# A change to a kernel

A Trainium2 kernel in Tile. Each change is traced through the code before it is run; then its result is given, and at the end why.

## The inputs

From the reference program:

~~~python
D_MODEL = 1024
BATCH = 1
SEQ = 512
DEPTH = 2
HEAD_DIM = 64
MOBA_HEADS = D_MODEL // (2 * HEAD_DIM)
MOBA_BLOCK = 256
MOBA_TOPK = 3
NSA_HEADS = D_MODEL // (2 * HEAD_DIM)
NSA_KV_GROUPS = 2
NSA_HEADS_PER_GROUP = NSA_HEADS // NSA_KV_GROUPS
NSA_CMP_BLOCK = 32
NSA_CMP_STRIDE = 16
NSA_CMP_HIDDEN = 256
NSA_SLC_BLOCK = 64
NSA_TOPN = 16
NSA_WINDOW = 512
NSA_FORCE_SCORE = 1e6
FOX_HEADS = D_MODEL // HEAD_DIM
D_FF = 4 * D_MODEL
REL_BUCKETS = 32
REL_MAX_DISTANCE = 1024
QUERY_BLOCK = 128
SEQ_ALIGN = MOBA_BLOCK
RMS_EPS = 1e-5
NEG_INF = -1e30
MOBA_W = MOBA_HEADS * HEAD_DIM
NSA_W = NSA_HEADS * HEAD_DIM
NSA_KV_W = NSA_KV_GROUPS * HEAD_DIM
EVEN_SPLITS = (MOBA_W, MOBA_W, MOBA_W, NSA_W) + (NSA_KV_W,) * 6 + (3 * NSA_HEADS,)
EVEN_IN = sum(EVEN_SPLITS)
FOX_W = FOX_HEADS * HEAD_DIM
ODD_SPLITS = (FOX_W, FOX_W, FOX_W, FOX_HEADS)
ODD_IN = sum(ODD_SPLITS)
N_BIAS_HEADS = MOBA_HEADS + NSA_HEADS
kernel_name = 'moba_nsa_fox_hybrid_trunk'
def setup_inputs(seed: int = 0) -> dict:
    key = jax.random.key(seed)
    ks = jax.random.split(key, 20)
    f32 = jnp.float32
    def nrm(k, shape, scale):
        return jax.random.normal(k, shape, f32) * scale
    n_even = (DEPTH + 1) // 2
    n_odd = DEPTH // 2
    cmp_in = NSA_CMP_BLOCK * HEAD_DIM
    return {
        'x': nrm(ks[0], (BATCH, SEQ, D_MODEL), 1.0),
        'rel_bias': nrm(ks[1], (REL_BUCKETS, N_BIAS_HEADS), 0.5),
        'mix_norm': 1.0 + nrm(ks[2], (DEPTH, D_MODEL), 0.02),
        'mlp_norm': 1.0 + nrm(ks[3], (DEPTH, D_MODEL), 0.02),
        'even_w_in': nrm(ks[4], (n_even, D_MODEL, EVEN_IN), D_MODEL ** -0.5),
        'even_w_out': nrm(ks[5], (n_even, MOBA_W + NSA_W, D_MODEL), (MOBA_W + NSA_W) ** -0.5),
        'cmp_pos_k': nrm(ks[6], (n_even, NSA_CMP_BLOCK, HEAD_DIM), 0.2),
        'cmp_pos_v': nrm(ks[7], (n_even, NSA_CMP_BLOCK, HEAD_DIM), 0.2),
        'cmp_k_w1': nrm(ks[8], (n_even, cmp_in, NSA_CMP_HIDDEN), cmp_in ** -0.5),
        'cmp_k_w2': nrm(ks[9], (n_even, NSA_CMP_HIDDEN, HEAD_DIM), NSA_CMP_HIDDEN ** -0.5),
        'cmp_v_w1': nrm(ks[10], (n_even, cmp_in, NSA_CMP_HIDDEN), cmp_in ** -0.5),
        'cmp_v_w2': nrm(ks[11], (n_even, NSA_CMP_HIDDEN, HEAD_DIM), NSA_CMP_HIDDEN ** -0.5),
        'odd_w_in': nrm(ks[12], (n_odd, D_MODEL, ODD_IN), D_MODEL ** -0.5),
        'odd_b_forget': 3.0 + nrm(ks[13], (n_odd, FOX_HEADS), 0.5),
        'odd_w_out': nrm(ks[14], (n_odd, FOX_W, D_MODEL), FOX_W ** -0.5),
        'mlp_w1': nrm(ks[15], (DEPTH, D_MODEL, D_FF), D_MODEL ** -0.5),
        'mlp_w2': nrm(ks[16], (DEPTH, D_FF, D_MODEL), D_FF ** -0.5),
        'final_norm': 1.0 + nrm(ks[17], (D_MODEL,), 0.02),
    }
def setup_inputs(seed=0):
    import zlib
    import numpy as np
    out = dict(_drawn_inputs(seed))
    spreads = {}
    factors = {'mix_norm': 5.896, 'cmp_pos_k': 8.0, 'final_norm': 2.875}
    for name, (base, spread) in spreads.items():
        noise = np.random.default_rng([zlib.crc32(name.encode()), seed]).standard_normal(out[name].shape)
        drawn = base * np.exp(spread * noise) if base else spread * noise
        out[name] = __import__('jax').numpy.asarray(drawn.astype(out[name].dtype))
    for name, factor in factors.items():
        out[name] = (out[name] * factor).astype(out[name].dtype)
    return out
~~~

## The kernel

This version passes the check below. Parts that the changes do not touch are left out, as marked.

~~~python
from contextlib import ExitStack
import concourse.bass as bass
import concourse.tile as tile
from concourse import mybir
from concourse.masks import make_identity
F32 = mybir.dt.float32
FR = mybir.dt.float32r
I32 = mybir.dt.int32
F16 = mybir.dt.float16
AF = mybir.ActivationFunctionType
ALU = mybir.AluOpType
AX = mybir.AxisListType
P = 128
S = 512
D = 1024
NT = S // P
KD = D // P
# ... lines 18 to 22 left out
ROOT_BITS = 0x5F3759DF
RSQRT_BITS = 0x5F3759DF - (1 << 22) - (1 << 31)
SEG = [0, 128, 384, 768]
P_UP = 32768.0
V_UP = 32768.0
PTW = 1280
BANKS = [(0, [(0, 0)]), (512, [(1, 0), (3, 384)]), (1024, [(2, 0)])]
PTOFF = {0: 0, 1: 512, 3: 896, 2: 1024}
BUCKET_START = list(range(16)) + [16, 21, 27, 35, 46, 59, 77, 99, 128, 166, 216, 280, 363, 470]
W_RAW = 1024
MIX0_LOW = "DDDDDDDDDDDDPDPDPDPPPDDDPPPDPDPPPPDDDDDDPDDDDPDPPPPDDDPPDPDD"
# ... lines 34 to 41 stand in the diff
        self.n = 0
        self.pieces = 0
        self.phase = "D"
        self.wout = {}
        e = ctx.enter_context
        PS = bass.MemoryType.PSUM
        self.const = e(tc.tile_pool(name="const", bufs=1))
        self.sm = e(tc.tile_pool(name="sm", bufs=8))
        self.vh = e(tc.tile_pool(name="vh", bufs=4))
        self.xtp = e(tc.tile_pool(name="xtp", bufs=1))
        self.raw = e(tc.tile_pool(name="raw", bufs=5))
        self.whl = e(tc.tile_pool(name="whl", bufs=3))
        self.ps = e(tc.tile_pool(name="ps", bufs=2, space=PS))
# ... lines 55 to 59 left out
    def nm(self, s):
        self.n += 1
        return f"{s}_{self.n}"
    def psum(self, tag):
        return self.ps.tile([P, 512], F32, tag=tag, name=self.nm(tag))
    def split(self, srcs, shape, pool):
# ... lines 66 to 68 left out
        raw = self.raw.tile([P, W_RAW], F32, tag="raw", name=self.nm("raw"))
        rv = raw[:, :n].rearrange("p (a b) -> p a b", a=a)
        for c0, c1, src in srcs:
            self.last_load = nc.sync.dma_start(rv[:, :, c0:c1], src)
        def parts(squares=None):
            hl = (pool or self.whl).tile([P, 2, W_RAW], FR, tag="whl", name=self.nm("whl"))
            nc.scalar.activation(hl[:, 0, :n], raw[:, :n], AF.Copy)
            if squares is not None:
                c, scratch, out = squares
                scratch = scratch[:, :n].rearrange("p (a b) -> p a b", a=a)
                nc.scalar.activation(scratch[:, :, :c], rv[:, :, :c], AF.Square, accum_out=out)
            eng = nc.gpsimd if self.phase[self.pieces % len(self.phase)] == "P" else nc.vector
            self.pieces += 1
            eng.tensor_tensor(hl[:, 1, :n], raw[:, :n], hl[:, 0, :n].bitcast(F32), op=ALU.subtract)
            hv = hl[:, :, :n].rearrange("p t (a b) -> p t a b", a=a)
            return [(hv[:, 0, i], hv[:, 1, i]) for i in range(a)]
        return parts
    def load_cols(self, w, ranges):
# ... lines 87 to 90 left out
        for k0 in range(0, v.shape[1], step):
            k1 = min(k0 + step, v.shape[1])
# ... lines 93 to 100 left out
    def rows(self, w, r0, n, pool=None):
        out = []
        for k in range(n):
            v = w[r0 + k * P:r0 + (k + 1) * P, :].rearrange("(k p) c -> p k c", p=P)
            out += self.split([(0, D, v)], (1, D), pool)()
        return out
    def mm3(self, ps, ahl, bhl, first, last):
        mm = self.nc.tensor.matmul
        mm(ps, ahl[0], bhl[0], start=first, stop=False)
        mm(ps, ahl[0], bhl[1], start=False, stop=False)
        self.mm_last = mm(ps, ahl[1], bhl[0], start=False, stop=last)
    def proj_t(self, ps, w, c0, x, halves=False, part=None):
# ... lines 113 to 125 left out
    def inv_rms(self, h, cuts, sq_out):
        nc = self.nc
        st = self.sm.tile([P, 8], F32, tag="nrm", name=self.nm("nrm"))
# ... lines 129 to 135 left out
        nc.vector.tensor_scalar(y.bitcast(I32), m.bitcast(I32), 1, None, op0=ALU.logical_shift_right)
        nc.vector.tensor_scalar(y.bitcast(I32), y.bitcast(I32), -1, RSQRT_BITS, op0=ALU.mult, op1=ALU.add)
        for _ in range(3):
# ... lines 139 to 143 left out
        v.tensor_scalar(y.bitcast(I32), m.bitcast(I32), 1, None, op0=ALU.logical_shift_right)
        v.tensor_scalar(y.bitcast(I32), y.bitcast(I32), -1, RSQRT_BITS, op0=ALU.mult, op1=ALU.add)
        for _ in range(3):
# ... lines 147 to 153 left out
    def first_tokens(self, xs, small, pos_t, st, row, calls, n, dump, spill, zero):
# ... lines 155 to 162 left out
        ssq, y, m, u, ny = (st[:, i] for i in range(5))
        diag = small[:, 384:]
        gain = st[:, 5:7].rearrange("p a b -> p (a b)")
# ... lines 166 to 170 left out
        wc, made, pts = [], [], {}
        def low(i, eng):
            hl, raw, w, a = made[i]
            pin(eng.tensor_tensor(hl[:, 1, :w], raw[:, :w], hl[:, 0, :w].bitcast(F32), op=ALU.subtract))
        def high(i, cut=0):
            hl = self.whl.tile([P, 2, W_RAW], FR, tag="whl", name=self.nm("whl"))
            raw, w, a = calls[i]
# ... lines 178 to 180 left out
            hv = hl[:, :, :w].rearrange("p t (a b) -> p t a b", a=a)
# ... lines 182 to 187 left out
        part = lambda v, t, k: v[:, k, t * P:(t + 1) * P]
# ... lines 189 to 223 left out
        by = lambda term, ks: [(term, k) for k in ks]
# ... lines 225 to 251 left out
        for t in range(1, NT):
# ... lines 253 to 269 left out
            if t < NT - 1:
                c = len(terms_t)
                for j, (b, e) in enumerate(((0, c - 15), (c - 15, c - 6))):
# ... lines 273 to 279 left out
        def finish():
            for i in range(NT):
                nc.gpsimd.tensor_scalar(diag[:, i * P:(i + 1) * P], self.ident, y[:, i:i + 1], 1.0, op0=ALU.mult, op1=ALU.mult)
            pr = self.psum("s")
            mm_(pr, self.ones, diag[:, :S], start=True, stop=True)
            nc.scalar.activation(row, pr, AF.Copy)
            pp = self.psum("pt")
# ... lines 287 to 290 left out
        for t in range(NT):
# ... lines 292 to 294 left out
    def row_tile(self, row, name):
        g = self.raw.tile([P, W_RAW], F32, tag="raw", name=self.nm(name))[:, :D]
        self.bcast_row(g, row)
        return g
    def norm_t16(self, hs, g, gain, pool):
        nc = self.nc
        v = nc.vector
# ... lines 302 to 320 stand in the diff
                    k = 4 * j + i
                    nc.tensor.transpose(pt[:, i * P:(i + 1) * P], xn[:, k * P:(k + 1) * P], self.ident)
                pv = pt.rearrange("p (k c) -> p k c", k=4)
                dh, dl = (x[:, i, 4 * j:4 * j + 4, t * P:(t + 1) * P] for i in range(2))
                self.x_act = nc.scalar.activation(dh, pv, AF.Copy)
                self.x_dve = v.tensor_tensor(dl, pv, dh, op=ALU.subtract)
        def short():
            v.tensor_scalar(m, ssq[:, :NT], 0.5 / D, 0.5 * RMS_EPS, op0=ALU.mult, op1=ALU.add)
            self.newton(m, y, u)
            v.reciprocal(near, near)
            v.tensor_tensor(y, y, near, op=ALU.mult)
# ... lines 332 to 334 left out
    def scales16(self, squares, out, tag, behind=None):
        nc = self.nc
        n = squares.shape[1]
        ps = self.psum(tag)
        with self.tc.issue_after(behind.ins) if behind else ExitStack():
            nc.tensor.matmul(ps[:, :n], self.ones, squares, start=True, stop=True)
        y = out[:, 0]
        def step(after):
            with self.tc.issue_after(after.ins):
                nc.vector.tensor_copy(y, ps[:, :n])
                nc.vector.tensor_scalar(y.bitcast(I32), y.bitcast(I32), 1, None, op0=ALU.logical_shift_right)
# ... lines 346 to 359 stand in the diff
        out = []
        for f, (raw, t) in enumerate(zip(raws, tiles)):
            y = scale[:, 0, f:f + 1]
            nc.scalar.activation(t[:, 0], raw, AF.Copy, scale=y)
            nc.vector.scalar_tensor_tensor(t[:, 1], raw, y, t[:, 0], op0=ALU.mult, op1=ALU.subtract)
            out.append([[t[:, i, P * k:P * k + P] for i in range(2)] for k in range(KD)])
        return out
    def up_tiles(self, s):
        if s % 2:
# ... lines 369 to 386 stand in the diff
        xlo = self.xtp.tile([P, KD, S], FR, tag="xlo", name=self.nm("xlo"))
        for t in range(NT):
            xn = self.raw.tile([P, W_RAW], F32, tag="raw", name=self.nm("xn"))
            if plain:
                for c in (slice(0, D // 2), slice(D // 2, D)):
                    nc.vector.tensor_tensor(xn[:, c], hs[t][:, c], g[:, c], op=ALU.mult)
            else:
                self.norm(hs[t], xn, g)
            for j in range(2):
                pt = self.psum("pt")
                for i in range(4):
                    k = 4 * j + i
                    nc.tensor.transpose(pt[:, i * P:(i + 1) * P], xn[:, k * P:(k + 1) * P], self.ident)
# ... lines 400 to 402 left out
                self.x_act = nc.scalar.activation(dh, pv, AF.Copy)
                self.x_dve = nc.vector.tensor_tensor(dl, pv, dh.bitcast(F32), op=ALU.subtract)
        return xhi, xlo
    def sub(self, out, ps, hi, scale=None):
        if scale is None:
            self.sub_last = self.nc.vector.tensor_tensor(out, ps, hi.bitcast(F32), op=ALU.subtract)
        else:
            self.nc.vector.scalar_tensor_tensor(out, ps, scale, hi.bitcast(F32), op0=ALU.mult, op1=ALU.subtract)
    def round(self, out, src):
        self.nc.gpsimd.tensor_scalar(out, src, 1.0, 1.0, op0=ALU.mult, op1=ALU.mult)
    def softmax(self, passes, band, gate):
        nc = self.nc
        pt = self.pP.tile([P, PTW], F32, tag="P", name=self.nm("P"))
        st = self.sm.tile([P, 3, 4], F32, tag="sst", name=self.nm("sst"))
        for qi in range(NT):
            w = P * (qi + 1)
            ps = self.psum("s")
            for i, (q, k) in enumerate(passes):
                nc.tensor.matmul(ps[:, :w], q[:, qi * P:(qi + 1) * P], k[:, :w],
                                 start=i == 0, stop=i == len(passes) - 1)
            seg = pt[:, SEG[qi]:SEG[qi] + w]
            mn, sm, r = (st[:, a, qi:qi + 1] for a in range(3))
            nc.vector.tensor_tensor_reduce(seg, ps[:, :w], band[:, S - w:S], 1.0, 3e38, ALU.add, ALU.min, mn)
            nc.scalar.activation(seg, seg, AF.Exp, bias=mn, scale=-1.0, accum_out=sm)
            nc.vector.reciprocal(r, sm)
            nc.gpsimd.tensor_scalar(seg, seg, r, 1.0 if gate is None else gate[:, qi:qi + 1], op0=ALU.mult, op1=ALU.mult)
        return pt
    def transpose_p(self, p):
        nc = self.nc
        hi = self.pPT.tile([P, PTW], FR, tag="PTh", name=self.nm("PTh"))
        lo = self.pPT.tile([P, PTW], FR, tag="PTl", name=self.nm("PTl"))
        for off, js in BANKS:
            pt = self.psum("pt")
            w = 0
            for j, c in js:
                for qi in range(j, NT):
                    a = SEG[qi] + j * P
                    b = c + (qi - j) * P
                    nc.tensor.transpose(pt[:, b:b + P], p[:, a:a + P], self.ident)
                    w = max(w, b + P)
            nc.scalar.activation(hi[:, off:off + w], pt[:, :w], AF.Copy)
            nc.vector.tensor_tensor(lo[:, off:off + w], pt[:, :w], hi[:, off:off + w].bitcast(F32), op=ALU.subtract)
        return hi, lo
    def softmax_t(self, passes, band):
        nc = self.nc
        pt = self.pP.tile([P, PTW], F32, tag="P", name=self.nm("P"))
        st = self.sm.tile([P, 3, 4], F32, tag="sst", name=self.nm("sst"))
        hl = self.pHL.tile([P, 2, PTW], F16, tag="HL", name=self.nm("HL"))
        for qi in (3, 2, 1, 0):
# ... lines 452 to 459 stand in the diff
            self.p_act = nc.scalar.activation(seg, seg, AF.Exp, bias=mn, scale=-1.0, accum_out=sm)
        nc.vector.reciprocal(st[:, 2], st[:, 1])
        nc.vector.tensor_tensor(st[:, 2], st[:, 2], self.p_up, op=ALU.mult)
        blocks = lambda v, off, n, step: v[:, off:].rearrange("p (j c) -> p j c", c=P)[:, 0:step * (n - 1) + 1:step, :]
        for qi in (1, 0):
            seg = pt[:, SEG[qi]:SEG[qi] + P * (qi + 1)]
            nc.gpsimd.tensor_scalar(seg, seg, st[:, 2, qi:qi + 1], 1.0, op0=ALU.mult, op1=ALU.mult)
        for a, off, n in ((0, 0, 2), (2 * P, PTOFF[1], 1)):
            seg = pt[:, a:a + n * P]
            h, l = (hl[:, i, off:off + n * P] for i in range(2))
            self.p_act = nc.scalar.activation(h, seg, AF.Copy)
            self.p_low = nc.gpsimd.tensor_tensor(l, seg, h, op=ALU.subtract)
        for qi in (3, 2):
            r = st[:, 2, qi:qi + 1]
            for j0, n, off in ((0, 3, qi * P), (3, 1, PTOFF[3]))[:qi - 1]:
                seg = blocks(pt, SEG[qi] + j0 * P, n, 1)
                h, l = (blocks(hl[:, i], off, n, 3) for i in range(2))
                self.p_act = nc.scalar.activation(h, seg, AF.Copy, scale=r)
                self.v_last = nc.vector.scalar_tensor_tensor(l, seg, r, h, op0=ALU.mult, op1=ALU.subtract)
        t = self.pHT.tile([P, 2 * PTW // P, P], F16, tag="HT", name=self.nm("HT"))
# ... lines 480 to 487 left out
    def value_scale(self, squares, gain, out):
        nc = self.nc
        n = squares.shape[1]
        ps = self.psum("s")
        nc.tensor.matmul(ps[:, :n], self.ones, squares, start=True, stop=True)
        y, u = out[:, 0:1], out[:, 1:2]
        nc.vector.tensor_reduce(u, ps[:, :n], axis=AX.X, op=ALU.add)
        nc.vector.tensor_scalar(y.bitcast(I32), u.bitcast(I32), 1, None, op0=ALU.logical_shift_right)
        nc.vector.tensor_scalar(y.bitcast(I32), y.bitcast(I32), -1, 0x5F3759DF, op0=ALU.mult, op1=ALU.add)
        nc.vector.tensor_tensor(y, y, gain, op=ALU.mult)
        nc.vector.reciprocal(u, y)
        nc.vector.tensor_scalar(u, u, 1.0 / P_UP, None, op0=ALU.mult)
    def pv(self, po, pt, vs, first, last, after=None):
        def mm(*args, **kw):
            nonlocal after
            i = self.nc.tensor.matmul(*args, **kw)
            if after is not None:
                self.tc.add_manual_dep(i.ins, after.ins.name, mybir.DependencyInfo(
                    mybir.DependencyClass.Sync, mybir.DependencyReason.DATA), reason="turned by then")
                after = None
            return i
        js = [0, 1, 3, 2]
        for i, j in enumerate(js):
# ... lines 511 to 513 left out
            self.pv_last = mm(po[:, j * P:], vs[j], pt[1][:, o:o + w], start=False, stop=last and i == 3)
    def pv_pair(self, po, ts, vs, after):
        tv = [t.rearrange("p (a b) c -> p a (b c)", a=2) for t in ts]
        for i, j in enumerate([0, 1, 3, 2]):
            w = S - j * P
            o = PTOFF[j]
            for n, (x, y) in enumerate(((0, 0), (1, 0), (0, 1))):
                for a in range(2):
                    ins = self.nc.tensor.matmul(po[HD * a:HD * a + HD, j * P:], vs[a][j][:, y], tv[a][:, x, o:o + w],
                                                start=i == 0 and n == 0, stop=i == 3 and n == 2)
                    self.pv_last = ins
                    if i == n == a == 0:
                        self.tc.add_manual_dep(ins.ins, after.ins.name, mybir.DependencyInfo(
                            mybir.DependencyClass.Sync, mybir.DependencyReason.DATA), reason="turned by then")
    def split_pair(self, po, scale):
        hl = self.pO.tile([P, 2, S], FR, tag="O", name=self.nm("O"))
        self.nc.scalar.activation(hl[:, 0], po, AF.Copy, scale=scale)
        self.sub(hl[:, 1], po, hl[:, 0], scale)
        return hl
    def combine(self, po, o, lower, scale=None):
        a, b = (slice(0, HD), slice(HD, P)) if lower else (slice(HD, P), slice(0, HD))
        if scale is None:
            self.nc.scalar.activation(o[a], po[b], AF.Copy)
            self.v_last = self.nc.vector.tensor_tensor(o[a], po[a], o[a], op=ALU.add)
        else:
            self.nc.scalar.activation(o[a], po[b], AF.Copy, scale=scale[b])
            self.nc.vector.scalar_tensor_tensor(o[a], po[a], scale[a], o[a], op0=ALU.mult, op1=ALU.add)
    def split_o(self, o):
        hl = self.pO.tile([P, 2, S], FR, tag="O", name=self.nm("O"))
# ... lines 543 to 564 stand in the diff
        nc.sync.dma_start(rb, I["rel_bias"])
        tb = pool.tile([33, 16], F32, tag="tb", name="tb")
        with self.tc.issue_after(self.after_lo.ins):
            nc.vector.memset(tb, -NEG)
            nc.vector.tensor_scalar(tb[0:32], rb, -1.0, None, op0=ALU.mult)
        eh = pool.tile([33, 640], F32, name="onehot")
        nc.sync.dma_start(eh, I["bucket_onehot"])
        vb = pool.tile([16, 640], F32, name="vb")
        for a, b in ((0, 512), (512, 640)):
            ps = self.psum("s")
# ... lines 575 to 591 left out
    def stack_q(self, ps, r):
        o = slice(HD, P) if r.start == 0 else slice(0, HD)
        qs = self.pQ.tile([P, S], FR, tag="QS", name=self.nm("QS"))
        self.nc.scalar.activation(qs[r], ps[r], AF.Copy, scale=-SCALE)
        self.sub(qs[o], ps[r], qs[r], -SCALE)
        return qs
    def stack_k(self, ps, r):
        o = slice(HD, P) if r.start == 0 else slice(0, HD)
        ks = self.pK.tile([P, S], FR, tag="KS", name=self.nm("KS"))
        self.nc.scalar.activation(ks[r], ps[r], AF.Copy)
        self.round(ks[o], ks[r].bitcast(F32))
        return ks
    def stack_kl(self, ps, r, ks):
        o = slice(HD, P) if r.start == 0 else slice(0, HD)
        kl = self.pL.tile([P, S], FR, tag="KL", name=self.nm("KL"))
# ... lines 607 to 611 left out
    def mixer0(self):
        self.phase, self.pieces = MIX0_LOW, 0
        nc, I, tc = self.nc, self.I, self.tc
        w = I["even_w_in"][0]
        wo = I["even_w_out"][0]
        lo, hi = slice(0, HD), slice(HD, P)
        with ExitStack() as cx:
# ... lines 619 to 632 left out
            def load_v(k0, k1):
                raw = self.raw.tile([P, W_RAW], F32, tag="raw", name=self.nm("raw"))
# ... lines 635 to 640 left out
            small = self.pP.tile([P, PTW], F32, tag="P", name="small")
            dump = [self.pP.tile([P, PTW], F32, tag="P", name=f"dump{i}")[:, :D] for i in range(2)]
# ... lines 643 to 651 left out
            hs = xs
# ... lines 653 to 658 left out
            st = a1.tile([P, 7, NT], F32, name="rms")
# ... lines 660 to 699 left out
            with tc.tile_pool(name="cmp", bufs=1) as cp:
                blocks, hid, wcmp, rgs = {}, {}, {}, {}
                def cmp_w(c):
                    raw = self.raw.tile([P, W_RAW], F32, tag="raw", name=self.nm("raw"))
# ... lines 704 to 710 left out
                def cmp_in(c):
                    wc = [tuple(v[:, P * k:P * k + P] for v in wcmp[c]) for k in range(KD)]
# ... lines 713 to 731 left out
                for s in MIX0_CMP.split():
                    op, arg = s[0], int(s[1:] or 0)
# ... lines 734 to 753 left out
                    elif op == "h":
                        c, part = divmod(arg, 10)
                        if part == 0:
                            hid[c] = self.psum("o")
                        self.compress_hidden(hid[c], blocks[c], c, part)
                    elif op == "a":
                        hid[arg] = self.compress_act(hid[arg], arg, cp)
                    else:
                        self.compress_out((hid[0], hid[1]), cp, kcc, vcs)
            nc.vector.tensor_scalar(gates, gates, 1.0, None, op0=ALU.add)
# ... lines 764 to 769 left out
            def nsa_pair(g, i, qs, ptc):
                o = o2.tile([P, S], F32, tag="o", name=self.nm("o"))
                for jj, r in enumerate((lo, hi)):
                    j = 2 * i + jj
                    head = 4 * g + j
                    with self.prio():
                        b = self.band(8 + head)
                        po = self.psum("o")
                        nc.tensor.matmul(po, vcf[g][j], ptc[0], start=True, stop=False)
                        nc.tensor.matmul(po, vcf[g][j], ptc[1], start=False, stop=False)
                        for bi in range(2):
# ... lines 781 to 783 left out
                            self.pv(po, pt, [self.flat(vn[t][:, 2 * bi + g]) for t in range(NT)], False, bi == 1)
                        self.combine(po, o, jj == 0)
                return self.split_o(o)
            def moba_pair(i, qs, ks, kls):
                o = o2.tile([P, S], F32, tag="o", name=self.nm("o"))
                for j, r in enumerate((lo, hi)):
                    head = 2 * i + j
                    with self.prio():
                        b = self.band(head)
                        p = self.softmax([(qs[j], ks[j]), (qs[j], kls[j])], b, None)
                        pt = self.transpose_p(p)
                        po = self.psum("o")
                        self.pv(po, pt, [self.flat(vm[t][:, head]) for t in range(NT)], True, True)
                        self.combine(po, o, j == 0)
                return self.split_o(o)
# ... lines 799 to 804 stand in the diff
                elif op == "c":
                    g = int(arg)
                    ck[g] = self.cmp_probs(g, q[g], kcc, gates, valid, b1, cbs.pop(g, None) or self.cmp_bands(g))
# ... lines 808 to 817 stand in the diff
                    g, i = divmod(int(arg), 2)
                    o[4 + int(arg)] = nsa_pair(g, i, q[g], ck[g])
# ... lines 820 to 826 stand in the diff
    def prio(self):
        return self.tc.high_priority(offset=400)
    def compress_blocks(self, rg, c, cp):
        nc, I = self.nc, self.I
        pT = self.pos[c]
        NB = 31
        W = 16 * 2 * NB
        rf = self.pP.tile([P, PTW], F32, tag="P", name=self.nm("rf"))
        rhl = [self.pPT.tile([P, PTW], FR, tag=tg, name=self.nm("rhl")) for tg in ("PTh", "PTl")]
        V = 8 * 4 * NB
        rv = rf[:, :W].rearrange("p (c g n) -> p c g n", c=16, g=2)
        for hh in range(2):
            for g in range(2):
                pb = pT[:, 8 * hh:8 * hh + 8].rearrange("p (c o) -> p c o", o=1).to_broadcast([P, 8, NB])
                nc.vector.tensor_tensor(rv[:, 8 * hh:8 * hh + 8, g, :], rg[:, :, g, hh:hh + NB], pb, op=ALU.add)
        for hh, t in enumerate(rhl):
# ... lines 843 to 846 left out
            nc.vector.tensor_tensor(tv[:, :, 1], src, tv[:, :, 0].bitcast(F32), op=ALU.subtract)
        return rhl
    def compress_hidden(self, ps, blocks, c, part):
        w1 = self.I["cmp_k_w1" if c == 0 else "cmp_v_w1"][0]
        mm = self.nc.tensor.matmul
        wc = self.cols(w1[512 * part:512 * (part + 1), :], [(0, 256)])
        for k in range(4):
            cc = 4 * part + k
            a = blocks[cc // 8][:, cc % 8 * 124:cc % 8 * 124 + P]
            mm(ps[:, :256], a, wc[k][0], start=cc == 0, stop=False)
            mm(ps[:, :256], a, wc[k][1], start=False, stop=cc == 15)
    def compress_act(self, ps, c, cp):
        nc = self.nc
        sg = cp.tile([124, 256], F32, tag="sg", name=self.nm("sg"))
        nc.scalar.activation(sg, ps[:124, :256], AF.Copy)
        hp = self.psum("pt")
# ... lines 863 to 866 left out
        nc.scalar.activation(z, pv[:, :, 62:124], AF.Copy)
        nc.vector.tensor_tensor(z, pv[:, :, :62], z, op=ALU.add)
        nc.scalar.activation(e, z, AF.Exp, scale=-1.0)
# ... lines 870 to 874 left out
    def compress_out(self, hps, cp, kcc, vcs):
        nc, I = self.nc, self.I
        hk, hv = hps
        w2 = []
        for c, nm in enumerate(("cmp_k_w2", "cmp_v_w2")):
# ... lines 880 to 909 left out
    def cmp_bands(self, g, pool=None):
        nc = self.nc
        cb = self.pP.tile([P, PTW], F32, tag="P", name=self.nm("cb"))[:, :S].rearrange("p (q h n) -> p q h n", q=4, h=4)
        nc.gpsimd.memset(cb, -NEG)
        bands = [self.band(8 + 4 * g + j, pool, tag) for j, tag in enumerate(("band0", "band1", "rg1", "rg0"))] if pool else [None] * 4
        for j, b in enumerate(bands):
            b = b or self.band(8 + 4 * g + j)
            for qi in range(NT):
                n = 8 * qi + 7
                c0 = 415 - 128 * qi
                nc.gpsimd.tensor_copy(cb[:, qi, j, :n], b[:, c0:c0 + 16 * (n - 1) + 1:16])
        return cb
    def cmp_probs(self, g, qs, kcc, gates, valid, b1, cb):
        nc = self.nc
        ps2 = [self.psum("s") for _ in range(2)]
        for qi in range(NT):
# ... lines 926 to 936 left out
        st = b1.tile([P, 2, 16], F32, tag="cst", name=self.nm("cst"))
# ... lines 938 to 941 left out
        nc.scalar.activation(cbf, cbf, AF.Exp, scale=-1.0)
# ... lines 943 to 950 left out
        for qi in range(NT):
# ... lines 952 to 957 left out
    def mlp(self, layer, hs, final=None):
        self.phase, self.pieces = MLP_LOW, 0
        nc, I = self.nc, self.I
        w1, w2 = I["mlp_w1"][layer], I["mlp_w2"][layer]
        with ExitStack() as cx:
            pool = lambda name, bufs: cx.enter_context(self.tc.tile_pool(name=f"{name}{layer}", bufs=bufs))
            m3 = pool("mlpr", 2)
# ... lines 965 to 975 left out
            def load(s, pool, tag, behind):
                tiles = self.up_tiles(s)
# ... lines 978 to 981 left out
            def up_split(s, scale, after):
                raws, tiles = loaded.pop(s)
                sc, step = scale
                step(after)
                ready[s] = self.up_split(raws, sc, tiles), sc
            gain = ready[0][1][:, :, 4:5]
# ... lines 988 to 990 left out
            after = self.x_act, self.x_dve
# ... lines 992 to 994 left out
            scale = {}
# ... lines 996 to 1026 left out
            def parts(src):
# ... lines 1028 to 1047 left out
            def weights(s):
                q = {}
                for j in (1, 0):
                    for i in range(2):
                        raw = mr.tile([P, W_RAW], F32, tag="w", name=self.nm("w"))
# ... lines 1053 to 1056 left out
                def behind():
# ... lines 1058 to 1063 left out
                    t = mw.tile([P, 2, W_RAW], FR, tag="whl", name=self.nm("whl"))
# ... lines 1065 to 1068 left out
                def add(out, a_, b_, op):
# ... lines 1070 to 1088 left out
            def down(s, act):
# ... lines 1090 to 1093 left out
                for n, w in weights(s):
                    where, opens, to = plan[n]
                    for tt in range(2):
# ... lines 1097 to 1114 left out
                        if to is not None:
                            t = 2 * to[1] + tt
                            hv = hs[t][:, half[to[0]]]
                            self.added = nc.vector.scalar_tensor_tensor(hv, ps, by_token(t), hv, op0=ALU.mult, op1=ALU.add)
            def finish(t, cuts):
                xn = self.raw.tile([P, W_RAW], F32, tag="raw", name=self.nm("xn"))[:, :D]
                sq = m3.tile([P, S], F32, tag="r", name=self.nm("sq"))
                y = self.inv_rms(hs[t], cuts, lambda i: sq[:, :cuts[i + 1] - cuts[i]])
                for i in range(len(cuts) - 1):
                    sl = slice(cuts[i], cuts[i + 1])
                    nc.gpsimd.tensor_tensor(xn[:, sl], hs[t][:, sl], g[:, sl], op=ALU.mult)
                if t < NT - 1:
                    for c in half:
                        nc.gpsimd.tensor_scalar(xn[:, c], xn[:, c], y, 1.0, op0=ALU.mult, op1=ALU.mult)
                        nc.sync.dma_start(self.out[0, t * P:(t + 1) * P, c], xn[:, c])
                else:
                    a, b = slice(0, 448), slice(448, D)
                    nc.scalar.activation(xn[:, a], xn[:, a], AF.Copy, scale=y)
                    nc.vector.tensor_scalar(xn[:, b], xn[:, b], y, None, op0=ALU.mult)
                    nc.scalar.dma_start(self.out[0, t * P:(t + 1) * P, a], xn[:, a])
                    nc.sync.dma_start(self.out[0, t * P:(t + 1) * P, b], xn[:, b])
            def down_plain(s, act):
                b = [[parts(self.flat(act[j][:, l])) for l in range(2)] for j in range(2)]
                wcs = [self.rows(w2, 512 * s + 128 * c, 1, ml if c == 3 else mw) for c in range(4)]
                for t in range(NT):
                    c = P * (t % 2)
                    ends = final is not None and t == NT - 1
                    cuts = (0, 512, 768, 1024) if ends else (0, 512, 1024)
                    for n in range(len(cuts) - 1):
                        sl = slice(cuts[n], cuts[n + 1])
                        ps = self.psum("o" if n == 1 else "s")[:, :cuts[n + 1] - cuts[n]]
                        for i in range(4):
                            k = slice(256 * (i % 2) + c, 256 * (i % 2) + c + P)
                            hl = b[i // 2][t // 2]
                            wc = wcs[i][0]
                            self.mm3(ps, (hl[:, 0, k], hl[:, 1, k]), (wc[0][:, sl], wc[1][:, sl]), i == 0, i == 3)
                        hv = hs[t][:, sl]
                        with self.prio() if ends else ExitStack():
                            nc.vector.scalar_tensor_tensor(hv, ps, by_token(t), hv, op0=ALU.mult, op1=ALU.add)
                    if final is not None:
                        with self.prio() if ends else ExitStack():
                            finish(t, cuts)
            prev = up(0)
            for s in range(8):
                nxt = up(s + 1) if s < 7 else None
                (down if s < 7 else down_plain)(s, prev)
# ... lines 1161 to 1166 stand in the diff
        lo, hi = slice(0, HD), slice(HD, P)
        with ExitStack() as cx:
            pool = lambda name, bufs: cx.enter_context(self.tc.tile_pool(name=name, bufs=bufs))
            self.pP = pool("fP", 3)
            self.pHL = pool("fHL", 2)
            self.pHT = pool("fHT", 4)
            last = pool("fW", 1)
            a1 = cx.enter_context(self.tc.tile_pool(name="attf1", bufs=1))
            self.p_up = a1.tile([P, NT], F32, name="pup")
# ... lines 1176 to 1178 left out
            dump = a1.tile([P, W_RAW], F32, name="dump")
            def value_weights(c, ranges):
                calls = self.load_cols(w, ranges)
                return [pair for i, call in enumerate(calls) for pair in call((256, dump, vsq[:, c, i:i + 1]))], len(calls)
# ... lines 1183 to 1185 left out
            x = self.norm_t(hs, g)
            self.bound_gain(g, vgain)
            zt = a1.tile([P, NT, 16], F32, name="zt")
# ... lines 1189 to 1195 left out
            V = [a1.tile([P, 16, 2, HD], F16, tag=f"v{t}", name=f"v{t}") for t in range(NT)]
            def values(c):
                wc, n = wv if c == 0 else value_weights(c, [(2048 + 256 * c, 2304 + 256 * c)])
                y = vscale[:, c, 0:1]
                for t in range(NT):
                    ps = self.psum("acc")
                    self.proj_n(ps, wc, 272 if c == 0 else 256, x, t)
# ... lines 1203 to 1211 left out
            def forget():
# ... lines 1213 to 1226 left out
                n1 = ft(self.pP, "P", "fn", F32)
                n, one = n1[:16, :S], n1[:16, S:2 * S]
                nc.gpsimd.memset(one, 1.0)
                nc.vector.tensor_tensor_scan(n, one, e, 0.0, ALU.mult, ALU.add)
                rows = [a1.tile([16, 2, S], FR, name=f"frow{i}") for i in range(2)]
                nc.scalar.activation(rows[0][:, 0], n, AF.Copy)
                nc.vector.tensor_tensor(rows[0][:, 1], n, rows[0][:, 0].bitcast(F32), op=ALU.subtract)
                nc.gpsimd.memset(rows[1][:, 0].bitcast(F32), -1.0)
                nc.gpsimd.memset(rows[1][:, 1].bitcast(F32), 1.0)
                for d, r_, a, b in ((0, 1, 0, 1), (1, 1, 0, 1), (2, 0, 0, 2), (4, 0, 0, 2), (6, 1, 1, 2), (7, 1, 1, 2)):
                    nc.sync.dma_start(fd[:, d:d + b - a], rows[r_][:, a:b].bitcast(F32))
            def qk(i):
                wc = self.cols(w, [(128 * i, 128 * i + 128)])
                psq = self.psum("acc")
                self.proj_t(psq, wc, 0, x)
                wc = self.cols(w, [(1024 + 128 * i, 1024 + 128 + 128 * i)])
                psk = self.psum("acc")
                self.proj_t(psk, wc, 0, x)
                st = []
                for j, r in enumerate((lo, hi)):
                    head = 2 * i + j
                    q1 = pq.tile([P, S], FR, tag="Q1", name=self.nm("Q1"))
                    q2 = pq.tile([68, S], FR, tag="Q2", name=self.nm("Q2"))
                    k1 = pq.tile([P, S], FR, tag="K1", name=self.nm("K1"))
                    k2 = pq.tile([68, S], FR, tag="K2", name=self.nm("K2"))
                    nc.sync.dma_start(q2[64:68].bitcast(F32), fd[head, 0:4])
                    nc.sync.dma_start(k2[64:68].bitcast(F32), fd[head, 4:8])
                    with self.tc.high_priority(offset=0):
                        nc.scalar.activation(q1[lo], psq[r], AF.Copy, scale=-SCALE)
                        self.round(q2[lo], q1[lo].bitcast(F32))
                        self.sub(q1[hi], psq[r], q1[lo], -SCALE)
                        nc.scalar.activation(k1[lo], psk[r], AF.Copy)
                        self.round(k1[hi], k1[lo].bitcast(F32))
                        self.sub(k2[lo], psk[r], k1[lo])
                    st.append((q1, k1, q2, k2))
                return st
            todo = []
            def behind():
                i, ts = todo.pop()
                with self.prio():
                    po = self.psum("o")
                    vs = [[V[t][:, 2 * i + j] for t in range(NT)] for j in range(2)]
                    self.pv_pair(po, ts, vs, self.p_act)
# ... lines 1270 to 1292 stand in the diff
                    pair(int(arg), st[int(arg)])
# ... lines 1294 to 1300 stand in the diff
       "cmp_k_w1", "cmp_k_w2", "cmp_v_w1", "cmp_v_w2", "odd_w_in", "odd_b_forget", "odd_w_out",
       "mlp_w1", "mlp_w2", "final_norm"]
def bucket_onehot():
    import numpy as np
    d = 511 - np.arange(640)
    e = np.zeros((33, 640), np.float32)
    b = np.searchsorted(np.array(BUCKET_START), np.maximum(d, 0), side="right") - 1
# ... lines 1308 to 1310 left out
def kernel(**inputs):
# ... lines 1312 to 1315 left out
    arrays, I = {}, {}
    for name in INS:
        a = np.ascontiguousarray(inputs[name])
        arrays[f"in_{name}"] = a
        I[name] = nc.dram_tensor(f"in_{name}", a.shape, mybir.dt.from_np(a.dtype), kind="ExternalInput").ap()
    a = bucket_onehot()
    arrays["in_bucket_onehot"] = a
    I["bucket_onehot"] = nc.dram_tensor("in_bucket_onehot", a.shape, F32, kind="ExternalInput").ap()
    out = nc.dram_tensor("out_0", (1, S, D), F32, kind="ExternalOutput").ap()
    with tile.TileContext(nc, schedule_with_timeline_sim=True) as tc, ExitStack() as ctx:
        trunk = Trunk(ctx, tc, I, out)
        hs = trunk.mixer0()
        trunk.mlp(0, hs)
        trunk.fox(hs)
        trunk.mlp(1, hs, final=I["final_norm"])
    r = run_bass_kernel_spmd(nc, [arrays], core_ids=[0])
    return r.results[0]["out_0"]
~~~

## The check

Each version is built for the chip and then run in the instruction-level simulator with its race detector on. The run must end, and the outputs must be finite and agree with the reference within bounds. A version can fail by a data race, a semaphore race, a deadlock, NaN or inf, wrong values, a read of memory that it has not written, or a refusal by the build. The simulator fills memory that was never written with NaN and refuses most reads of bytes that still belong to an earlier tile. Tile gives a tile its slot at its first write; tiles of one tag take their slots in the order in which the code first writes them, while other ready work may be reordered; a deadlock over slots is found when the kernel is built.

## Change 1, to the kernel above

~~~diff
--- before.py
+++ after.py
@@ -34,8 +34,8 @@
 FOX_LOW = "DDDPDDDPPPDPDPDDDDPPDPDDDPDPDPDPDD"
 MLP_LOW = "DDDD"
 MIX0_CMP = "b w1 w0 c1 p1 c0 n0 r h10 h11 n1 r p0 h12 h13 r h00 q0 d0 r a1 h01 h02 r h03 q1 r a0 z"
-MIX0_ORDER = "c0 k1 q1 n0 v1 v0 k0 n1 m1 c1 m0 k2 n2 o45:0123 o0:0123 n3 k3 m2 x0 m3 y o17:0123 o6:012 o23:01 o6:3 o23:23"
-FOX_ORDER = "v0 f k0 k1 p0 k2 v1 p1 k3 p2 o01:0123 k4 v2 p3 k5 p4 k6 v3 p5 k7 p6 o23:0123 x1 p7 y o45:012 o67:01 o45:3 o67:23"
+MIX0_ORDER = "c0 k1 q1 n0 v1 v0 k0 n1 m1 c1 m0 k2 n2 o45:0123 o0:0123 n3 k3 x0 m2 y m3 o17:0123 o6:23 z01 o623:01 z23 o23:23"
+FOX_ORDER = "v0 f k0 k1 p0 k2 v1 p1 k3 p2 o01:0123 k4 v2 p3 k5 p4 k6 v3 p5 k7 p6 o23:0123 x1 p7 y z01 o45:012 z23 o67:01 o45:3 o67:23"
 class Trunk:
     def __init__(self, ctx, tc, I, out):
         self.ctx, self.tc, self.nc, self.I, self.out = ctx, tc, tc.nc, I, out
@@ -302,19 +302,18 @@
         x = self.xtp.tile([P, 2, KD, S], F16, tag="xhi", name=self.nm("x16"))
         ssq = pool.tile([P, NT + 1], F32, name=self.nm("ssq"))
         near, scale, m, y, u = (pool.tile([P, NT], F32, name=self.nm("nr")) for _ in range(5))
-        halves = (slice(0, D // 2), slice(D // 2, D))
         for t in range(NT):
             xn = self.raw.tile([P, W_RAW], F32, tag="raw", name=self.nm("xn"))
             one = lambda a: a[:, t:t + 1]
-            for i, c in enumerate((slice(0, D),) if t < NT - 1 else halves):
-                nc.scalar.activation(xn[:, c], hs[t][:, c], AF.Square, accum_out=ssq[:, t + i:t + i + 1])
+            for i, c in enumerate((slice(0, KD),) if t < NT - 1 else (slice(0, KD // 2), slice(KD // 2, KD))):
+                nc.scalar.activation(x[:, 1, c, t * P:(t + 1) * P], hs[t].rearrange("p (k c) -> p k c", k=KD)[:, c], AF.Square,
+                                     accum_out=ssq[:, t + i:t + i + 1])
             if t == NT - 1:
                 v.tensor_tensor(one(ssq), one(ssq), ssq[:, NT:], op=ALU.add)
-            v.tensor_scalar(one(near).bitcast(I32), one(ssq).bitcast(I32), 1, None, op0=ALU.logical_shift_right)
-            v.tensor_scalar(one(near).bitcast(I32), one(near).bitcast(I32), -1, ROOT_BITS, op0=ALU.mult, op1=ALU.add)
-            v.tensor_tensor(one(scale), one(near), gain, op=ALU.mult)
-            for c in halves:
-                v.scalar_tensor_tensor(xn[:, c], hs[t][:, c], one(scale), g[:, c], op0=ALU.mult, op1=ALU.mult)
+            nc.gpsimd.tensor_tensor(xn, hs[t], g, op=ALU.mult)
+            nc.gpsimd.tensor_scalar(one(near).bitcast(I32), one(ssq).bitcast(I32), -0.5, ROOT_BITS, op0=ALU.mult, op1=ALU.add)
+            nc.gpsimd.tensor_tensor(one(scale), one(near), gain, op=ALU.mult)
+            nc.scalar.activation(xn, xn, AF.Copy, scale=one(scale))
             for j in range(2):
                 pt = self.psum("pt")
                 for i in range(4):
@@ -346,14 +345,14 @@
                 nc.vector.tensor_scalar(y.bitcast(I32), y.bitcast(I32), -1, ROOT_BITS + (15 << 23), op0=ALU.mult, op1=ALU.add)
                 nc.vector.reciprocal(out[:, 1], y)
         return step
-    def up_load(self, layer, s, pool, tag, tiles, squares, behind=None):
+    def up_load(self, layer, s, pool, tag, tiles, squares, behind=None, scratch=None):
         w = self.I["mlp_w1"][layer]
         raws = [pool.tile([P, W_RAW], F32, tag=tag, name=self.nm("w1")) for _ in range(4)]
         for f, raw in enumerate(raws):
             c = 512 * s + P * f
             self.nc.sync.dma_start(raw.rearrange("p (k c) -> p k c", k=KD), w[:, c:c + P].rearrange("(k p) c -> p k c", p=P))
             with self.tc.issue_after(behind.ins) if behind else ExitStack():
-                self.nc.scalar.activation(tiles[f][:, 1], raw, AF.Square, accum_out=squares[:, f:f + 1])
+                self.nc.scalar.activation(tiles[f][:, 1] if scratch is None else scratch, raw, AF.Square, accum_out=squares[:, f:f + 1])
         return raws
     def up_split(self, raws, scale, tiles):
         nc = self.nc
@@ -369,18 +368,20 @@
             return [t[:, j] for t in (self.whl.tile([P, 2, 2, W_RAW], F16, tag="whl", name=self.nm("w16")) for _ in range(2)) for j in range(2)]
         t = self.xtp.tile([P, 4, 2, W_RAW], F16, tag="xlo", name=self.nm("w16"))
         return [t[:, j] for j in range(4)]
-    def prepare_mlp(self, layer):
+    def prepare_mlp(self, layer, behind=None, scratch=None):
         nc = self.nc
         st = self.const.tile([P, 3, 5], F32, name=self.nm("upst"))
         g8 = self.const.tile([P, KD], F32, name=self.nm("g8"))
         nc.sync.dma_start(g8, self.I["mlp_norm"][layer].rearrange("(p k) -> p k", k=KD))
         tiles = self.up_tiles(0)
-        raws = self.up_load(layer, 0, self.raw, "raw", tiles, st[:, 0])
+        raws = self.up_load(layer, 0, self.raw, "raw", tiles, st[:, 0], behind, scratch)
         nc.scalar.activation(g8, g8, AF.Square, accum_out=st[:, 0, 4:5])
-        def rest():
-            self.scales16(st[:, 0], st[:, 1:], "s", self.pv_last)(self.v_last)
-            self.first_up = self.up_split(raws, st[:, 1:], tiles), st[:, 1:]
-        self.prepare_rest = rest
+        self.first_up = [], st[:, 1:]
+        def rest(product, after):
+            self.scales16(st[:, 0], st[:, 1:], "s", product)(after)
+        def part(f):
+            self.first_up[0].extend(self.up_split(raws[f:f + 1], st[:, 1:, f:f + 1], tiles[f:f + 1]))
+        self.prepare_rest, self.prepare_part = rest, part
     def norm_t(self, hs, g, plain=False):
         nc = self.nc
         xhi = self.xtp.tile([P, KD, S], FR, tag="xhi", name=self.nm("xhi"))
@@ -452,8 +453,8 @@
             w = P * (qi + 1)
             ps = self.psum("s" if qi % 2 else "pt")
             for i, (q, k) in enumerate(passes):
-                nc.tensor.matmul(ps[:, :w], q[:, qi * P:(qi + 1) * P], k[:, :w],
-                                 start=i == 0, stop=i == len(passes) - 1)
+                self.logits_last = nc.tensor.matmul(ps[:, :w], q[:, qi * P:(qi + 1) * P], k[:, :w],
+                                                    start=i == 0, stop=i == len(passes) - 1)
             seg = pt[:, SEG[qi]:SEG[qi] + w]
             mn, sm = (st[:, a, qi:qi + 1] for a in range(2))
             nc.vector.tensor_tensor_reduce(seg, ps[:, :w], band[:, S - w:S], 1.0, 3e38, ALU.add, ALU.min, mn)
@@ -543,22 +544,33 @@
         self.round(hl[:, 0], o)
         self.nc.gpsimd.tensor_tensor(hl[:, 1], o, hl[:, 0].bitcast(F32), op=ALU.subtract)
         return hl
-    def out_proj(self, w, arg, os, hs, pools={}):
+    def out_row(self, w, i, raw, parts, eng):
+        nc = self.nc
+        raw = raw.tile([P, PTW if raw is self.pP else W_RAW], F32, tag="P" if raw is self.pP else "raw", name=self.nm("raw"))
+        nc.sync.dma_start(raw[:, :D], w[P * i:P * i + P, :])
+        t = parts.tile([P, 2, W_RAW], FR, tag="whl", name=self.nm("whl"))
+        hl = t[:, 0], t[:, 1]
+        nc.scalar.activation(hl[0], raw[:, :D], AF.Copy)
+        eng.tensor_tensor(hl[1], raw[:, :D], hl[0].bitcast(F32), op=ALU.subtract)
+        return hl
+    def out_proj(self, w, arg, os, hs, how={}):
         nc = self.nc
         pairs, tiles = ([int(a) for a in part] for part in arg.split(":"))
-        if tiles[0] == 0:
-            for i in pairs:
-                self.wout[i] = self.rows(w, P * i, 1, pools.get(i))[0]
+        for i in pairs:
+            if i not in self.wout:
+                self.wout[i] = self.out_row(w, i, *how[i]) if i in how else self.rows(w, P * i, 1)[0]
         for t in tiles:
+            ps = [self.psum("acc") for _ in range(2)]
+            for part in (pairs[:-1], pairs[-1:]) if len(pairs) > 2 and t == tiles[0] else (pairs,):
+                for n in range(2):
+                    for i in part:
+                        o, wc = os[i], self.wout[i]
+                        self.mm3(ps[n], (o[:, 0, t * P:(t + 1) * P], o[:, 1, t * P:(t + 1) * P]),
+                                 (wc[0][:, n * 512:(n + 1) * 512], wc[1][:, n * 512:(n + 1) * 512]),
+                                 i == pairs[0], i == pairs[-1])
             for n in range(2):
-                ps = self.psum("acc")
-                for k, i in enumerate(pairs):
-                    o, wc = os[i], self.wout[i]
-                    self.mm3(ps, (o[:, 0, t * P:(t + 1) * P], o[:, 1, t * P:(t + 1) * P]),
-                             (wc[0][:, n * 512:(n + 1) * 512], wc[1][:, n * 512:(n + 1) * 512]),
-                             k == 0, k == len(pairs) - 1)
                 hv = hs[t][:, n * 512:(n + 1) * 512]
-                nc.vector.tensor_tensor(hv, ps, hv, op=ALU.add)
+                nc.vector.tensor_tensor(hv, ps[n], hv, op=ALU.add)
     def band_setup(self, pool):
         nc, I = self.nc, self.I
         rb = pool.tile([32, 16], F32, tag="rb", name="rb")
@@ -799,6 +811,7 @@
             def moba_v(c):
                 values(self.cols(w, [(1024 + 256 * c, 1280 + 256 * c)]), 256, [v[:, 4 * c:4 * c + 4] for v in vm])
             ck, o = {}, {}
+            how = {2: (self.pP, self.whl, nc.vector), 3: (self.pP, self.whl, nc.gpsimd)}
             def step(op, arg):
                 if op == "q":
                     q[1] = nsa_q(1, 0) + nsa_q(1, 1)
@@ -808,10 +821,12 @@
                 elif op == "v":
                     moba_v(int(arg))
                 elif op == "x":
-                    self.prepare_mlp(int(arg))
+                    self.prepare_mlp(int(arg), self.pv_last)
                 elif op == "y":
-                    self.prepare_rest()
-                    self.phase = "D"
+                    self.prepare_rest(self.pv_last, self.v_last)
+                elif op == "z":
+                    for f in arg:
+                        self.prepare_part(int(f))
                 elif op == "k":
                     k[int(arg)] = moba_qk(int(arg))
                 elif op == "n":
@@ -820,7 +835,7 @@
                 elif op == "m":
                     o[int(arg)] = moba_pair(int(arg), *k[int(arg)])
                 elif op == "o":
-                    self.out_proj(wo, arg, o, hs)
+                    self.out_proj(wo, arg, o, hs, how)
             for s in MIX0_ORDER.split():
                 step(s[0], s[1:])
         return hs
@@ -1161,6 +1176,7 @@
                 prev = nxt
     def fox(self, hs):
         self.phase, self.pieces = FOX_LOW, 0
+        self.wout = {}
         nc, I = self.nc, self.I
         w = I["odd_w_in"][0]
         wo = I["odd_w_out"][0]
@@ -1270,23 +1286,28 @@
                     o[i] = self.split_pair(po, vscale[:, i // 2, 1:2])
             def pair(i, st):
                 ts = []
-                for q1, k1, q2, k2 in st:
+                for j, (q1, k1, q2, k2) in enumerate(st):
                     with self.prio():
                         ts.append(self.softmax_t([(q1, k1), (q2, k2)], band))
+                    if j == 0:
+                        self.logits_mid, self.v_mid = self.logits_last, self.v_last
                     if todo:
                         behind()
                 todo.append((i, ts))
             st, o = {}, {}
+            how = {5: (self.pP, self.whl, nc.vector), 6: (self.pP, self.whl, nc.vector), 7: (self.pP, last, nc.vector)}
             def step(op, arg):
                 if op == "v":
                     values(int(arg))
                 elif op == "f":
                     forget()
                 elif op == "x":
-                    self.prepare_mlp(int(arg))
+                    self.prepare_mlp(int(arg), None, last.tile([P, 2, W_RAW], FR, tag="whl", name="dump2")[:, 0])
                 elif op == "y":
-                    self.prepare_rest()
-                    self.phase = "D"
+                    self.prepare_rest(self.logits_mid, self.v_mid)
+                elif op == "z":
+                    for f in arg:
+                        self.prepare_part(int(f))
                 elif op == "k":
                     st[int(arg)] = qk(int(arg))
                 elif op == "p":
@@ -1294,7 +1315,7 @@
                 elif op == "o":
                     if int(arg.split(":")[0][-1]) not in o:
                         behind()
-                    self.out_proj(wo, arg, o, hs, {7: last})
+                    self.out_proj(wo, arg, o, hs, how)
             for s in FOX_ORDER.split():
                 step(s[0], s[1:])
 INS = ["x", "rel_bias", "mix_norm", "mlp_norm", "even_w_in", "even_w_out", "cmp_pos_k", "cmp_pos_v",
~~~

### Trace

1. The hunks in order.
   - `MIX0_ORDER`, `FOX_ORDER`: new placing of x/y/o steps and new `z` steps.
   - `norm_t16`: Square scratch moves from `xn` to `x[:, 1]` (tag xhi, F16). The gain product and the root guess go to GpSimd, the row scaling to ScalarE.
   - `up_load`: optional `scratch`.
   - `prepare_mlp`: `behind`, `scratch`, and the split done part by part.
   - `softmax_t`: records `logits_last`.
   - `out_row`/`out_proj`: caching in `self.wout`, two "acc" tiles at once, raw rows from `pP`.
   - mixer0 step table: `how`, `z`.
   - fox: `wout` reset, `logits_mid`/`v_mid`, `dump2` in `last`, `how`, `z`.

2. Does every (pair, tile) get added once? In mixer0, o45, o0 and o17 run tiles 0123. Pair 6 runs `o6:23` and then `o623:01`, whose parse is pairs [6,2,3], tiles [0,1]. Pairs 2 and 3 run 01 there and 23 in `o23:23`. All eight pairs cover tiles 0..3 once. In fox, 01 and 23 run 0123, 45 runs 012 then 3, 67 runs 01 then 23. Coverage is complete.

3. Can a cached weight be stale? The old test was `tiles[0] == 0`; the new one is `i not in self.wout`. `__init__` sets `{}` and fox now sets `self.wout = {}`, so odd layer pair 0 is loaded from `odd_w_out`. `o6:23` loads pair 6 although its first tile is 2, which the old test would have skipped. This closes.

4. Slots of whl (3). Mixer0: tiles for 1 and 7 end with o17. Pair 6 takes one, then 2 and 3 take two: three live in `o623:01`, none more. The `z` steps write tiles of `up_tiles(0)`, which for even s is tag xlo, so whl is untouched. Fox: 4 and 5 in whl, 6 in whl, 7 in `last` (1 slot). `dump2` holds that slot first, but its only accesses are the four Squares of x1, which wait for nothing in row 7. The slot comes free.

5. Slots of raw (5). x0 takes four until the `z` steps read them. Rows 1, 7 and 6 go through the remaining slot one after another; rows 2 and 3 use tag "P". Could part 0 wait on a row load? Its inputs are raws, `st[:, 1]` and the xlo tile; no output projection is among them. Fox: row 4 uses the fifth slot and 5, 6, 7 use `pP`, where the softmax tiles of p7 end once their halves are formed. No wait returns to its start.

6. `out_row` evaluates `PTW if raw is self.pP` and the tag before `raw` is rebound, so the shape is [128,1280] with tag "P", the size of the other P tiles. The load fills `[:, :D]`, and both later reads use `[:, :D]`. The subtraction on GpSimd or VectorE has only SBUF operands.

7. PSUM in `out_proj`. The `ps` pool has bufs=2, four tags used, eight banks. `ps = [acc, acc]` takes both acc banks. For `o623:01`, t=0: part (6,2) for n=0, n=1, then part (3) for n=0, n=1. `start` is true only for i=6's first matmul per bank and `stop` for i=3's last. The PSUM page of the Trainium skill says a `first_mm` clears only its own bank, so interleaving two groups in two banks keeps both sums. At t=1 pairs run unsplit; last trip t=3 of `o23:23` likewise. Each next acc tile waits for the VectorE add that reads the old one; that add waits only on finished matmuls.

8. `prepare_part(f)`. `up_split(raws[f:f+1], st[:, 1:, f:f+1], tiles[f:f+1])` enumerates one item, so inner f is 0 and `scale[:, 0, 0:1]` is `st[:, 1, f]`. For f=3 this is column 3, and column 4 stays the gain. The list extends in order 0,1 then 2,3. `self.first_up` is a tuple holding the same list object, filled before `mlp` reads it. The index agrees.

9. Who writes `st[:, 1]` before part 0? `rest` runs `scales16(...)(after)` in `y`, and both orders have y before z01. Squares in columns 0..3 come from `up_load`, column 4 from g8. In mixer0 `pv_last` and `v_last` exist from n3 and m2. In fox `logits_mid` is a TensorE matmul and `v_mid` the VectorE op of the first head of p7; both precede the tracing of y, so the edges point backwards. The edge of `behind` around the ScalarE Square has a TensorE target; edges are made only for the target's own engine, so it costs nothing in correctness.

10. Why scratch in fox: the xlo slot still belongs to fox's `x` until k7's projections. With `scratch`, tiles are first written in z01, after k7, p7; no projection of x follows. Mixer0 writes `tiles[f][:, 1]` in x0, after its last `k3`; its order has no q, v or k after x0. Each path leaves the tile written before it is read: `t[:, 0]` by Copy, then `t[:, 1]`.

11. `norm_t16` shapes. At t=0, output `x[:, 1, 0:8, 0:128]` is [128,8,128] and input `hs[t]` viewed [128,8,128]. At t=3, slices 0:4 and 4:8, accumulators columns 3 and 4, then summed. Every `ssq` column is written before its read. The scratch is later overwritten by `dl`; both writes are on one tile and Tile orders them. `dl` covers k 0..3 and 4..7, so no square remains. An F16 square overflows above |h| = 255; a residual stream of unit-scale normals plus projected values stays far below. The accumulator sums fp32 results by the ScalarE tables page.

12. Is `-0.5` on int bits sound? `bits * -0.5 + ROOT_BITS` replaces the shift and negation. The ordinary elementwise path on GpSimd computes in fp32, by the GPSIMD page, so the factor stays -0.5. For ssq near 1024..100000 the bits are about 1.15e9..1.20e9 and the result about 1.0e9, inside int32 and a positive float near 1/sqrt. Rounding by some tens of units is about 1e-5 relative. `short` takes `reciprocal(near)` and multiplies y by it, so the guess cancels whatever it is.

13. Neighbours. `xn` is first written whole by GpSimd (`hs * g`), scaled in place by ScalarE with a [128,1] pointer, and then transposed. All operands are SBUF. The GpSimd pair near→scale works on the same partitions, each core its own, and Tile adds the dependencies. `short` overwrites `near` only after the tracked reads. `gain` is used as before, but its call lies in left-out lines.

14. Removing `self.phase = "D"` only changes which engine does low parts in SBUF. `self.phase[self.pieces % len(self.phase)]` cannot run out of range.

15. Forecast: no fault was found. The riskiest new access is the `-0.5` bit product on GpSimd, closed by fp32 arithmetic and by the cancelling reciprocal; next comes the long hold of the four raw tiles, closed by the rows 2, 3, 5, 6, 7 going to tag "P" and one raw slot staying free. The run is expected to end with values in bounds.

Verdict before the run: it passes the check (chance of passing: 82 in 100).

### Result

The version passed the check.

## Why change 1 passed

A near version deadlocked:

~~~text
DeadlockException: Deadlock detected!
Tile O_506_3226 (needed by I-3227, InstTensorScalarPtr from kernel.py::414) is waiting for a slot of tag 'O' of pool 'l0O' (bufs=3); all of that tag's slots are held by O_286_2092, O_387_2624, O_459_2997.
Tile o_508_3235 (needed by I-3298, InstActivation from kernel.py::538) is waiting for a slot of tag 'o' of pool 'l0o' (bufs=1); all of that tag's slots are held by o_479_3097.
Tile w_637_4124 (needed by I-4125, InstDMACopy from kernel.py::1074) is waiting for a slot of tag 'w' of pool 'mlpraw0' (bufs=5); all of that tag's slots are held by w1_588_3687, w1_589_3688, w1_590_3689, w1_591_3690, w_636_4122.
[cut]
~~~

From that version to this one (the hunks that bear on the fault; 5 others are left out):

~~~diff
--- before.py
+++ after.py
@@ -35,6 +35,6 @@
 MLP_LOW = "DDDD"
 MIX0_CMP = "b w1 w0 c1 p1 c0 n0 r h10 h11 n1 r p0 h12 h13 r h00 q0 d0 r a1 h01 h02 r h03 q1 r a0 z"
-MIX0_ORDER = "c0 k1 q1 n0 v1 v0 k0 n1 m1 c1 m0 k2 n2 o45:0123 o0:0123 n3 x0 k3 m2 y m3 z0123 o17:012 o623:01 o17:3 o623:23"
-FOX_ORDER = "v0 f k0 k1 p0 k2 v1 p1 k3 p2 o01:0123 k4 v2 p3 k5 p4 k6 v3 p5 k7 p6 o23:0123 x1 p7 y z0123 o45:012 o67:01 o45:3 o67:23"
+MIX0_ORDER = "c0 k1 q1 n0 v1 v0 k0 n1 m1 c1 m0 k2 n2 o45:0123 o0:0123 n3 k3 x0 m2 y m3 o17:0123 o6:23 z01 o623:01 z23 o23:23"
+FOX_ORDER = "v0 f k0 k1 p0 k2 v1 p1 k3 p2 o01:0123 k4 v2 p3 k5 p4 k6 v3 p5 k7 p6 o23:0123 x1 p7 y z01 o45:012 z23 o67:01 o45:3 o67:23"
 class Trunk:
     def __init__(self, ctx, tc, I, out):
@@ -561,17 +557,19 @@
         nc = self.nc
         pairs, tiles = ([int(a) for a in part] for part in arg.split(":"))
-        if tiles[0] == 0:
-            for i in pairs:
+        for i in pairs:
+            if i not in self.wout:
                 self.wout[i] = self.out_row(w, i, *how[i]) if i in how else self.rows(w, P * i, 1)[0]
         for t in tiles:
+            ps = [self.psum("acc") for _ in range(2)]
+            for part in (pairs[:-1], pairs[-1:]) if len(pairs) > 2 and t == tiles[0] else (pairs,):
+                for n in range(2):
+                    for i in part:
+                        o, wc = os[i], self.wout[i]
+                        self.mm3(ps[n], (o[:, 0, t * P:(t + 1) * P], o[:, 1, t * P:(t + 1) * P]),
+                                 (wc[0][:, n * 512:(n + 1) * 512], wc[1][:, n * 512:(n + 1) * 512]),
+                                 i == pairs[0], i == pairs[-1])
             for n in range(2):
-                ps = self.psum("acc")
-                for k, i in enumerate(pairs):
-                    o, wc = os[i], self.wout[i]
-                    self.mm3(ps, (o[:, 0, t * P:(t + 1) * P], o[:, 1, t * P:(t + 1) * P]),
-                             (wc[0][:, n * 512:(n + 1) * 512], wc[1][:, n * 512:(n + 1) * 512]),
-                             k == 0, k == len(pairs) - 1)
                 hv = hs[t][:, n * 512:(n + 1) * 512]
-                nc.vector.tensor_tensor(hv, ps, hv, op=ALU.add)
+                nc.vector.tensor_tensor(hv, ps[n], hv, op=ALU.add)
     def band_setup(self, pool):
         nc, I = self.nc, self.I
~~~

The riskiest place is the slot order of tag "O" in mixer0. By the message, pool 'l0O' has three slots. When m2 asks for one in `split_o`, the outputs of pairs 1, 6 and 7 likely hold them. `O_506_3226` is likely pair 2's, since `o_508_3235` comes next and waits for `o_479_3097`, still unread by the pending `round`.

This version runs `o17:0123` before any step that needs pair 2 or 3, so all readers of pairs 1 and 7 come first and two slots fall free.

The near version has `o17:012 o623:01 o17:3`. Tile 3 of pairs 1 and 7, their last reader, comes after `o623:01`. Its "acc" tiles may be first written only after those of `o623:01`. The two "acc" buffers of `o623:01` cannot be finished without pair 2, and pair 2 waits for an "O" slot that only `o17:3` frees. The rule, first writes of one tag in code order, is the stated Tile rule; the counts come from the message and `bufs=2`.

`o6:23` needs only pair 6, and `if i not in self.wout` lets it load the row at tile 2. The 'mlpraw0' entry is likely a consequence: the held `w1` tiles await later work. The message is cut, so further waits are unknown.

On a chip. No chip run of this version is shown, and a pass in the simulator leaves that open.

The trace in hindsight. The forecast was right, but the deciding check is missing. Step 2 parsed the order and proved coverage. Steps 4 and 5 counted the whl and raw tiles and only named the "P" tiles, and step 7 counted the "acc" buffers, but none counted the "O" slots held across `o17:0123` and `o623:01`. "No wait returns to its start" in step 5 therefore rested on an incomplete list of tags. The pass settles that doubt for Tile's build, and also the value doubts of steps 11 and 12 within the check's bounds. Step 13 rested on a left-out call for `gain`, and step 11's range for h on an estimate.

To carry over. When the order of output-projection steps changes, list for each operand tag which tiles are still held when the next one is to be first written, and, if they fill all of the tag's slots, check that at least one of them has a last reader that does not stand behind an accumulator tile that needs the new one.
